# A change to a kernel

A Trainium2 kernel in Tile. Each change is traced through the code before it is run; then its result is given, and at the end why.

## The inputs

From the reference program:

~~~python
D_MODEL = 1024
BATCH = 1
SEQ = 512
DEPTH = 1
N_META = 16
EPS = 1e-6
ATT_HEADS = 8
ATT_HEAD_DIM = 64
ATT_WIDTH = ATT_HEADS * ATT_HEAD_DIM
Q_BLOCK = 128
HGRN_HEADS = 8
HGRN_K = 128
HGRN_V = 128
HGRN_KEY_WIDTH = HGRN_HEADS * HGRN_K
HGRN_WIDTH = HGRN_HEADS * HGRN_V
HGRN_CHUNK = 64
N_GROUPS = 4
EXPERTS_PER_GROUP = 8
N_EXPERTS = N_GROUPS * EXPERTS_PER_GROUP
TOP_K = 2
EXPERT_FF = 512
MOE_BLOCK = 128
IN_SIZES = (ATT_WIDTH, ATT_WIDTH, ATT_WIDTH, ATT_HEADS, HGRN_KEY_WIDTH, HGRN_KEY_WIDTH, HGRN_WIDTH, HGRN_WIDTH, D_MODEL, D_MODEL)
IN_WIDTH = sum(IN_SIZES)
kernel_name = 'hybrid_fox_hgrn2_hier_moe_block'
_drawn_inputs = setup_inputs
def setup_inputs(seed: int = 0) -> dict:
    key = jax.random.key(seed)
    ks = jax.random.split(key, 18)
    n = jax.random.normal
    f32 = jnp.float32
    return {
        'x': n(ks[0], (BATCH, SEQ, D_MODEL), f32),
        'meta_tokens': n(ks[1], (N_META, D_MODEL), f32),
        'norm_mix_w': 1.0 + 0.02 * n(ks[2], (DEPTH, D_MODEL), f32),
        'w_in': n(ks[3], (DEPTH, D_MODEL, IN_WIDTH), f32) * D_MODEL ** -0.5,
        'attn_forget_b': 3.0 + 0.5 * n(ks[4], (DEPTH, ATT_HEADS), f32),
        'hgrn_lb_logits': 0.1 * n(ks[5], (DEPTH + 1, HGRN_KEY_WIDTH), f32),
        'hgrn_norm_w': 1.0 + 0.02 * n(ks[6], (DEPTH, HGRN_V), f32),
        'w_attn_out': n(ks[7], (DEPTH, ATT_WIDTH, D_MODEL), f32) * ATT_WIDTH ** -0.5,
        'w_hgrn_out': n(ks[8], (DEPTH, HGRN_WIDTH, D_MODEL), f32) * HGRN_WIDTH ** -0.5,
        'w_o': n(ks[9], (DEPTH, D_MODEL, D_MODEL), f32) * D_MODEL ** -0.5,
        'norm_ffn_w': 1.0 + 0.02 * n(ks[10], (DEPTH, D_MODEL), f32),
        'w_router_group': n(ks[11], (DEPTH, D_MODEL, N_GROUPS), f32) * D_MODEL ** -0.5,
        'b_router_group': 0.01 * n(ks[12], (DEPTH, N_GROUPS), f32),
        'w_router_expert': n(ks[13], (DEPTH, D_MODEL, N_EXPERTS), f32) * D_MODEL ** -0.5,
        'b_router_expert': 0.01 * n(ks[14], (DEPTH, N_EXPERTS), f32),
        'w_expert_in': n(ks[15], (DEPTH, N_EXPERTS, D_MODEL, 2 * EXPERT_FF), f32) * D_MODEL ** -0.5,
        'w_expert_out': n(ks[16], (DEPTH, N_EXPERTS, EXPERT_FF, D_MODEL), f32) * EXPERT_FF ** -0.5,
        'norm_final_w': 1.0 + 0.02 * n(ks[17], (D_MODEL,), f32),
    }
def setup_inputs(seed=0):
    import zlib
    import numpy as np
    out = dict(_drawn_inputs(seed))
    spreads = {}
    factors = {'norm_mix_w': 2.969,
     'hgrn_norm_w': 16.431,
     'b_router_group': 26.597,
     'b_router_expert': 27.175,
     'norm_final_w': 8.239,
     'norm_ffn_w': 5.762}
    for name, (base, spread) in spreads.items():
        noise = np.random.default_rng([zlib.crc32(name.encode()), seed]).standard_normal(out[name].shape)
        drawn = base * np.exp(spread * noise) if base else spread * noise
        out[name] = jnp.asarray(drawn.astype(out[name].dtype))
    for name, factor in factors.items():
        out[name] = (out[name] * factor).astype(out[name].dtype)
    return out
~~~

## The kernel

This version passes the check below. Parts that the changes do not touch are left out, as marked.

~~~python
from contextlib import ExitStack
from itertools import chain
import numpy as np
import concourse.bass as bass
import concourse.tile as tile
from concourse import mybir
F32 = mybir.dt.float32
F32R = mybir.dt.float32r
BF16 = mybir.dt.bfloat16
I32 = mybir.dt.int32
U32 = mybir.dt.uint32
AF = mybir.ActivationFunctionType
ALU = mybir.AluOpType
AX = mybir.AxisListType
PSUM = bass.MemoryType.PSUM
M = 16
S = 512
L = M + S
D = 1024
KD = D // 128
NB = S // 128
EPS = 1e-6
NEG = -1.0e30
FAR = float(np.exp(25.0))
SLOT = 4 * L
SLOTS = 16
STREAM = 5
PIECES = 10
KEEP = 4
NP = 16
RING = 15
AHEAD = 2
class Stage:
    def __init__(self):
        self.side = []
    def add(self, gen):
        self.side.append(gen)
    def step(self, n=1):
        for _ in range(n):
            if not self.side:
                return
            try:
                next(self.side[0])
            except StopIteration:
                self.side.pop(0)
    def drain(self):
        while self.side:
            self.step()
def hybrid_block(tc, I, out, dbg=None):
    nc = tc.nc
    V, A, G, T = nc.vector, nc.scalar, nc.gpsimd, nc.tensor
    ctx = ExitStack()
    with ctx:
        sb = ctx.enter_context(tc.tile_pool(name="sb", bufs=1))
        ps = ctx.enter_context(tc.tile_pool(name="ps", bufs=1, space=PSUM))
        ctx.enter_context(tc.manual_schedule(engines={mybir.EngineType.SP}))
        def st(shape, dt=F32, tag=None, bufs=1, name=None):
            return sb.tile(shape, dt, tag=tag or name, bufs=bufs, name=name or tag)
        def slot(name, n=4, dt=F32, w=None, stream=False):
            t_ = sb.tile([128, SLOT], dt, tag="stream" if stream else "slot", bufs=STREAM if stream else SLOTS, name=name)
            w = w or {4: L, 2: 1024, 1: 2048}[n]
            return t_[:, :n * w].rearrange("p (n w) -> p n w", n=n)
        def piece(name, dt=F32, w=L, keep=False):
            return sb.tile([128, L], dt, tag="keep" if keep else "piece", bufs=KEEP if keep else PIECES, name=name)[:, :w]
        def bank(name, main=False):
            return ps.tile([128, 512], F32, tag="main" if main else "side", bufs=4, name=name)
        ident = st([128, 128], name="ident")
        io = piece("io", F32, 128)
        G.iota(io, pattern=[[1, 128]], base=0, channel_multiplier=-1, allow_small_or_imprecise_dtypes=True)
        V.tensor_scalar(ident, io, 0.0, None, op0=ALU.is_equal)
        mhalf = st([128, 8], name="mhalf")
        V.memset(mhalf, -0.5)
        ca, cc = slot("ca", 1)[:, 0], slot("cc", 1)[:, 0]
        used = {}
        def inside(c, n, dt=F32):
            o = used.get(id(c), 0)
            used[id(c)] = o + n
            return c[:, o:o + n].bitcast(dt)
        stage = Stage()
        state = {"n": 0}
        loads, tiles, made = [], [], {}
        def want(src, cols, parts):
            for o in parts:
                tiles.append((len(loads), o, min(parts[1] if len(parts) > 1 else cols, cols - o)))
            loads.append((src, cols))
        want(I["w_fa"], 1024, [0])
        for h in range(8):
            want(I["w_h"][2 * h], 2048, [0, 1024])
            want(I["w_h"][2 * h + 1], 2048, [0, 1024])
        for j in range(4):
            want(I["w_gh"][j], 2048, [0, 1024])
        for j in range(4):
            want(I["w_ho"][j], 2048, [0, 1024])
        for p in range(4):
            want(I["w_a"][p][:, :2048], 2048, [0, 1024])
            want(I["w_a"][p][:, 2048:], 1024, [0])
        for j in range(4):
            want(I["w_ga"][j], 2048, [0, 1024])
        for j in range(2):
            want(I["w_ao"][j], 2048, [0, 512, 1024, 1536])
        for n in range(2):
            for kk in range(2):
                want(I["w_o"][n, kk], 2048, [0, 1024])
        def fetch(i):
            if i < len(loads) and ("l", i) not in made:
                w = slot("w", 1, stream=True)[:, 0]
                nc.sync.dma_start(w[:, :loads[i][1]], loads[i][0])
                made["l", i] = w
        def cut(i):
            if i >= len(tiles) or ("s", i) in made:
                return
            li, o, c = tiles[i]
            fetch(li)
            w = made["l", li][:, o:o + c]
            ws = slot("ws", 2, F32R, stream=True)
            wh, wl = ws[:, 0, :c], ws[:, 1, :c]
            a = A.activation(wh, w, AF.Copy)
            b = V.tensor_tensor(wl, w, wh.bitcast(F32), op=ALU.subtract)
            if i < 2:
                tc.keep_in_program_order(a)
                tc.keep_in_program_order(b)
            made["s", i] = wh.rearrange("p (k c) -> p k c", c=128), wl.rearrange("p (k c) -> p k c", c=128)
        x2 = [slot(f"x{b}", 2) for b in range(2)]
        x = [x2[b // 2][:, b % 2] for b in range(NB)]
        xw = slot("xm", 2)
        xm = xw[:M, 0]
        nc.sync.dma_start(xm, I["meta"])
        nmw = xw[:, 1]
        nc.scalar.dma_start(nmw, I["norm_mix"].to_broadcast([128, D]))
        for b in range(NB):
            (nc.sync if b % 2 == 0 else nc.scalar).dma_start(x[b], I["x"][b * 128:(b + 1) * 128])
        fcol = st([128, 1], name="fcol")
        nc.sync.dma_start(fcol, I["fbias"])
        lbl = inside(cc, 16).rearrange("p (r h) -> p r h", r=2)
        nc.sync.dma_start(lbl, I["lbl"])
        hnw = st([128, 1], name="hnw")
        nc.sync.dma_start(hnw, I["hnw"])
        A.preload_act_table_set("natural_log_exp_and_others")
        uh = [slot(f"uh{i}", 4, F32R) for i in range(2)]
        ul = [slot(f"ul{i}", 4, F32R) for i in range(2)]
        def rms(src, n, scr):
            ss = st([128, 4], tag="ss", bufs=5, name="ss")
            for j in range(2):
                A.activation(scr[j], src[:, 512 * j:512 * j + 512], AF.Square, accum_out=ss[:n, j:j + 1])
            V.tensor_tensor(ss[:n, 2:3], ss[:n, 0:1], ss[:n, 1:2], op=ALU.add)
            V.tensor_scalar(ss[:n, 2:3], ss[:n, 2:3], 1.0 / D, EPS, op0=ALU.mult, op1=ALU.add)
            G.tensor_tensor(ss[:n, 3:4], ss[:n, 2:3], mhalf[:n, 0:1], op=ALU.pow)
            return ss[:n, 3:4]
        rows = {b: (M, xm, 0) if b < 0 else (128, x[b], M + 128 * b) for b in (0, 1, -1, 2, 3)}
        ys, rs_ = {}, {}
        for b, (n, src, c0) in rows.items():
            y = slot("y", 2)
            ys[b] = y[:, 0]
            G.tensor_tensor(ys[b][:n, 512:], src[:, 512:], nmw[:n, 512:], op=ALU.mult)
            rs_[b] = rms(src, n, [y[:n, 1, :512], y[:n, 1, 512:]])
        for b, (n, src, c0) in rows.items():
            y, r = ys[b], rs_[b]
            V.scalar_tensor_tensor(y[:n, :512], src[:, :512], r, nmw[:n, :512], op0=ALU.mult, op1=ALU.mult)
            A.activation(y[:n, 512:], y[:n, 512:], AF.Copy, scale=r)
            for i in range(2):
                pv = bank("pu").rearrange("p (k t) -> p k t", t=128)
                for k in range(4):
                    T.transpose(pv[:, k, :n], y[:n, 512 * i + 128 * k:512 * i + 128 * k + 128], ident[:n, :n])
                a, b_ = uh[i][:, :, c0:c0 + n], ul[i][:, :, c0:c0 + n]
                A.activation(a, pv[:, :, :n], AF.Copy)
                V.tensor_tensor(b_, pv[:, :, :n], a.bitcast(F32), op=ALU.subtract)
            if b == -1:
                cut(0)
        cut(0)
        cut(1)
        before = st([128, 128], BF16, name="before")
        V.tensor_scalar(before, io, 0.0, None, op0=ALU.is_gt)
        onesb = st([128, 128], BF16, name="onesb")
        V.memset(onesb, 1.0)
        ikey = st([128, 1], I32, name="ikey")
        for j in range(4):
            G.iota(ikey[32 * j:32 * j + 32], pattern=[[0, 1]], base=0, channel_multiplier=1)
        scr, scri = piece("scr"), piece("scri", I32)
        iq = scri[:, 0:32]
        G.iota(iq, pattern=[[1, 32]], base=0, channel_multiplier=0)
        key, keyi = scr[:, 320:328], scri[:, 192:200]
        qry = scr[:, 0:160].rearrange("p (j t) -> p j t", j=5)
        qryi = scri[:, 32:192].rearrange("p (j t) -> p j t", j=5)
        for j, sh in enumerate((0, 2, 3, 4, 5)):
            V.tensor_scalar(keyi[:, j:j + 1], ikey, sh, None, op0=ALU.logical_shift_right)
            V.tensor_copy(key[:, j:j + 1], keyi[:, j:j + 1])
            V.tensor_scalar(qryi[:, j], iq, sh, None, op0=ALU.logical_shift_right)
            V.tensor_copy(qry[:, j], qryi[:, j])
        mk = scr[:, 160:320].rearrange("p (j t) -> p j t", j=5)
        V.tensor_scalar(mk[:, 0], qry[:, 0], key[:, 0:1], None, op0=ALU.is_ge)
        V.tensor_scalar(mk[:, 1], qry[:, 1], key[:, 1:2], None, op0=ALU.is_equal)
        V.tensor_tensor(mk[:, 0], mk[:, 0], mk[:, 1], op=ALU.mult)
        for j in (1, 2, 3):
            V.tensor_scalar(mk[:, j], qry[:, j], key[:, j:j + 1], None, op0=ALU.is_gt)
            V.tensor_scalar(mk[:, 4], qry[:, j + 1], key[:, j + 1:j + 2], None, op0=ALU.is_equal)
            V.tensor_tensor(mk[:, j], mk[:, j], mk[:, 4], op=ALU.mult)
        m4c = inside(ca, 32 * NB, I32).rearrange("p (c t) -> p c t", c=NB)
        V.tensor_copy(m4c, mk[:, 0:1].to_broadcast([128, NB, 32]))
        mx_ = {}
        for j, w in ((1, 4), (2, 8), (3, 16)):
            mx_[w] = inside(ca, 16 * NB, I32).rearrange("p (c t) -> p c t", c=NB)
            V.tensor_copy(mx_[w].rearrange("p c (a t) -> p c a t", t=w),
                          mk[:, j].rearrange("p (a t) -> p a t", t=2 * w)[:, None, :, w:].to_broadcast([128, NB, 16 // w, w]))
        sel = inside(cc, 512, BF16).rearrange("p (h t) -> p h t", h=8)
        V.tensor_scalar(sel, qry[:, 0, 0:8, None].to_broadcast([128, 8, 128]), key[:, 0:1], -1.0,
                        op0=ALU.is_equal, op1=ALU.mult)
        identb = inside(cc, 64, BF16)
        V.tensor_copy(identb, ident)
        causal = inside(cc, 64, BF16)
        V.tensor_scalar(causal, io, 0.0, NEG, op0=ALU.is_gt, op1=ALU.mult)
        reset = inside(cc, L)
        V.memset(reset, 1.0)
        V.memset(reset[:, M:].rearrange("p (c t) -> p c t", c=NB)[:, :, 0:1], 0.0)
        zero1 = st([128, 1], name="zero1")
        V.memset(zero1, 0.0)
        def weights():
            i = state["n"]
            state["n"] += 1
            fetch(tiles[i][0])
            cut(i)
            if i + 1 < len(tiles):
                for j in range(AHEAD + 1):
                    fetch(tiles[i + 1][0] + j)
                cut(i + 1)
            return made.pop(("s", i))
        def mm3(p, wh, wl, mh, ml, nk, apart=False):
            for ii in ([[i] for i in range(len(p))] if apart else [range(len(p))]):
                for k in range(nk):
                    for j, (a, m) in enumerate(((wh, mh), (wh, ml), (wl, mh))):
                        for i in ii:
                            T.matmul(p[i], a[:, k], m(k, i), start=(k == 0 and j == 0), stop=(k == nk - 1 and j == 2))
                    stage.step()
        def proj(full):
            wh, wl = weights()
            if full:
                p = [bank("pj", True), bank("pk", True)]
                mm3([a[:, 0:264] for a in p], wh, wl, lambda k, i: uh[k // 4][:, k % 4, 264 * i:264 * i + 264],
                    lambda k, i: ul[k // 4][:, k % 4, 264 * i:264 * i + 264], KD, state["n"] <= 3)
                return [a[:, 0:264] for a in p]
            p = bank("pj", True)
            mm3([p], wh, wl, lambda k, i: uh[k // 4][:, k % 4, M:], lambda k, i: ul[k // 4][:, k % 4, M:], KD)
            return p
        def logistic(dst, src, floor=False):
            o = 0
            for p in src:
                A.activation(dst[:, o:o + p.shape[-1]], p, AF.Exp, scale=-1.0)
                o += p.shape[-1]
            V.tensor_scalar(dst, dst, FAR if floor else 2.0**63, None, op0=ALU.min)
            A.activation(dst, dst, AF.Ln, bias=1.0)
            A.activation(dst, dst, AF.Exp, scale=-1.0)
        def both(f, dst, src):
            for i in range(2):
                f(dst[:, 264 * i:264 * i + 264], src[i])
        pf = proj(True)
        fz = slot("fz")
        z, az, cf, t2 = (fz[:96, j] for j in range(4))
        both(lambda o, i_: V.tensor_scalar(o, i_[:96], fcol[:96], None, op0=ALU.add), z, pf)
        V.scalar_tensor_tensor(az, z, -1.0, z, op0=ALU.mult, op1=ALU.min)
        A.activation(az, az, AF.Exp)
        A.activation(az, az, AF.Ln, bias=1.0)
        V.scalar_tensor_tensor(z, z, 0.0, az, op0=ALU.min, op1=ALU.subtract)
        V.tensor_tensor_scan(cf, zero1[:96].to_broadcast([96, L]), z, 0.0, op0=ALU.add, op1=ALU.add)
        cb = inside(cc, L // 2, BF16)
        V.memset(cb, 0.0)
        V.tensor_copy(cb[0:96], cf)
        V.tensor_tensor(t2, cf, cb[0:96], op=ALU.subtract)
        V.tensor_copy(cb[32:64], t2[32:64])
        V.tensor_copy(cb[64:96], t2[64:96])
        V.tensor_tensor(t2[64:96], t2[64:96], cb[64:96], op=ALU.subtract)
        V.tensor_copy(cb[64:96], t2[64:96])
        if dbg:
            nc.sync.dma_start(dbg["c"], cf[0:8])
        lb = inside(cc, 32).rearrange("p (r h) -> p r h", r=4)
        V.tensor_tensor(lb[:, 2], lbl[:, 0], lbl[:, 1], op=ALU.max)
        for r in range(2):
            V.tensor_tensor(lb[:, r], lbl[:, r], lb[:, 2], op=ALU.subtract)
            A.activation(lb[:, r], lb[:, r], AF.Exp)
        V.tensor_tensor(lb[:, 2], lb[:, 0], lb[:, 1], op=ALU.add)
        V.reciprocal(lb[:, 3], lb[:, 2])
        V.tensor_tensor(lb[:, 0], lb[:, 0], lb[:, 3], op=ALU.mult)
        V.tensor_scalar(lb[:, 1], lb[:, 0], -1.0, 1.0, op0=ALU.mult, op1=ALU.add)
        ohT_h = [slot(f"ohh{i}", 4, F32R, S) for i in range(2)]
        ohT_l = [slot(f"ohl{i}", 4, F32R, S) for i in range(2)]
        sT = [inside(ca, S).rearrange("p (c t) -> p c t", c=NB) for i in range(2)]
        sD = [inside(ca, S // 4).rearrange("p (c t) -> p c t", c=NB) for i in range(2)]
        kt = inside(ca, 384).rearrange("p (c t) -> p c t", t=128)
        for i in range(2):
            V.memset(sT[i], 0.0)
            V.memset(sD[i], 0.0)
        mt_ = inside(cc, 256)[:M]
        LEV = (64, 32, 16, 8, 4)
        def hgrn(h, f, b, q, v, g, kd, qe):
            br = b[:, M:]
            def by(ap, w):
                return ap.rearrange("p (c t) -> p c t", t=w)
            ea, eb = slot("ea", 4, F32, S), slot("eb", 4, F32, S)
            fs = slot("fs", 4, F32, S)
            lev = [ea[:, 0], ea[:, 1], ea[:, 2], ea[:, 3], fs[:, 0]]
            qdg, kdg = eb[:, 0], eb[:, 2]
            vt, ss = (by(fs[:, j], 128) for j in (2, 3))
            pv = bank("pv")
            for c in range(NB):
                T.transpose(pv[:, 128 * c:128 * c + 128], v[:, M + 128 * c:M + 128 * c + 128], ident)
            A.activation(vt.rearrange("p c t -> p (c t)"), pv, AF.Copy)
            V.tensor_tensor(by(eb[:, 1], 128), by(br, 128)[:, :, 127:128].to_broadcast([128, 4, 128]), by(br, 128),
                            op=ALU.subtract)
            A.activation(eb[:, 1], eb[:, 1], AF.Exp)
            em = st([128, M], tag="em", bufs=2, name="em")
            A.activation(em, b[:, 0:M], AF.Exp, scale=-1.0, bias=b[:, M - 1:M])
            yield
            def levels(js):
                for j in js:
                    w = LEV[j]
                    n = S // (2 * w)
                    e, bb = by(lev[j], 2 * w), by(br, 2 * w)
                    an = bb[:, :, w - 1:w].to_broadcast([128, n, w])
                    V.tensor_tensor(e[:, :, :w], an, bb[:, :, :w], op=ALU.subtract)
                    V.tensor_tensor(e[:, :, w:], bb[:, :, w:], an, op=ALU.subtract)
# ... lines 319 to 413 left out
            V.tensor_scalar(rs[:, 1], rs[:, 0], 1.0 / 128, EPS, op0=ALU.mult, op1=ALU.add)
            G.tensor_tensor(rs[:, 2], rs[:, 1], mhalf[:, 0:4], op=ALU.pow)
            V.tensor_tensor(on.rearrange("p (c t) -> p c t", t=128), po.rearrange("p (c t) -> p c t", t=128),
                            rs[:, 2, :, None].to_broadcast([128, 4, 128]), op=ALU.mult)
            for _ in range(6):
                yield
# ... lines 420 to 423 left out
            V.scalar_tensor_tensor(oo, pt, hnw, g, op0=ALU.mult, op1=ALU.mult)
            A.activation(ohT_h[h // 4][:, h % 4], oo, AF.Copy)
            V.tensor_tensor(ohT_l[h // 4][:, h % 4], oo, ohT_h[h // 4][:, h % 4].bitcast(F32), op=ALU.subtract)
            yield
        for h in range(8):
            pf = proj(True)
            f, v, b, kd = (piece(n_, keep=n_ in "fv") for n_ in ("f", "v", "b", "kd"))
            q, g, qe = (piece(n_, F32, S) for n_ in ("q", "g", "qe"))
            logistic(f, pf, True)
            pi = proj(True)
            both(lambda o, i_: A.activation(o, i_, AF.Copy), v, pi)
            V.tensor_scalar(f, f, lb[:, 1, h:h + 1], lb[:, 0, h:h + 1], op0=ALU.mult, op1=ALU.add)
            A.activation(b, f, AF.Ln)
            V.tensor_tensor_scan(b, reset, b, 0.0, op0=ALU.mult, op1=ALU.add)
            V.tensor_scalar(f, f, -1.0, 1.0, op0=ALU.mult, op1=ALU.add)
            pq = proj(False)
            A.activation(q, pq, AF.Copy, scale=128 ** -0.5)
            pg = proj(False)
            logistic(g, [pg])
            stage.add(hgrn(h, f, b, q, v, g, kd, qe))
        mix = [slot(f"mix{i}", 4, F32, S) for i in range(2)]
        for d in range(KD):
            pg = proj(False)
            logistic(mix[d // 4][:, d % 4], [pg])
        stage.drain()
        if dbg:
            for i in range(2):
                nc.sync.dma_start(dbg["ohn"][i], ohT_h[i].bitcast(F32))
        for d in range(KD):
            wh, wl = weights()
            p = bank("py", True)
            mm3([p], wh, wl, lambda k, i: ohT_h[k // 4][:, k % 4], lambda k, i: ohT_l[k // 4][:, k % 4], KD)
            V.tensor_tensor(mix[d // 4][:, d % 4], p, mix[d // 4][:, d % 4], op=ALU.mult)
        oaT_h, oaT_l = slot("oah", 4, F32R, S), slot("oal", 4, F32R, S)
        def attend(pr, q, k, v):
            pa = slot("pa")
            pe, vt = pa[:, 0:3], pa[:, 3, :S].rearrange("p (c t) -> p c t", t=128)
            pv = bank("pv")
            for c in range(NB):
                T.transpose(pv[:, 128 * c:128 * c + 128], v[:, M + 128 * c:M + 128 * c + 128], ident)
            A.activation(vt.rearrange("p c t -> p (c t)"), pv, AF.Copy)
            yield
            pm = bank("pm")
            T.transpose(pm[:M, 0:128], v[:, 0:M], ident)
            vm = mt_[:, 128 * (pr % 2):128 * (pr % 2) + 128]
            V.tensor_copy(vm, pm[:M, :128])
            yield
            hd = [slice(64 * h, 64 * h + 64) for h in range(2)]
            pt_ = [slot("pt", 1)[:, 0] for _ in range(2)]
            pts = [p[:, 0:1664] for p in pt_]
            META = (1664, 1792, 1920, 896)
            def turned(i, ps_):
                pm = bank("ptm")
                for h in range(2):
                    pt = bank("ptr")
                    for c in range(i + 1):
                        T.transpose(pt[:, 128 * c:128 * c + 128], ps_[h][:, M + 128 * c:M + 128 * c + 128], ident)
                    T.transpose(pm[:M, 128 * h:128 * h + 128], ps_[h][:, 0:M], ident)
                    dst = bass.AP(pts[h].tensor, pts[h].offset + 128 * i, [list(pts[h].ap[0]), [384, i + 1], [1, 128]])
                    V.tensor_copy(dst, pt[:, :128 * (i + 1)].rearrange("p (c t) -> p c t", t=128))
                    V.tensor_copy(pt_[h][:M, META[i]:META[i] + 128], pm[:M, 128 * h:128 * h + 128])
                    yield
            tr = iter(())
            for i in range(NB):
                P = M + 128 * i
                qt = [q[hd[h], 128 * i:128 * i + 128] for h in range(2)]
                sp = [bank("s") for _ in range(2)]
                if i < 3:
                    parts = [[(sp[h], 0, P + 128)] for h in range(2)]
                else:
                    parts = [[(sp[h], 0, P), (bank("s2"), P, 128)] for h in range(2)]
                for j in range(len(parts[0])):
                    for h in range(2):
                        p_, k0, n = parts[h][j]
                        T.matmul(p_[:, :n], qt[h], k[hd[h], k0:k0 + n], start=True, stop=False)
                    for h in range(2):
                        p_, k0, n = parts[h][j]
                        T.matmul(p_[:, :n], sel[:, 2 * pr + h], cb[:, k0:k0 + n], start=False, stop=(k0 + n <= P))
                        if k0 + n > P:
                            T.matmul(p_[:, n - 128:n], identb, causal, start=False, stop=True)
                yield
                ps_ = [pe[:, (2 * i + h) % 3] for h in range(2)]
                for h in range(2):
                    mx = st([128, 8], tag="mx", bufs=4, name="mx")
                    for jj, (p_, k0, n) in enumerate(parts[h]):
                        V.tensor_reduce(mx[:, jj:jj + 1], p_[:, :n], axis=AX.X, op=ALU.max, negate=True)
                    if i == 3:
                        V.tensor_tensor(mx[:, 0:1], mx[:, 0:1], mx[:, 1:2], op=ALU.min)
                    for jj, (p_, k0, n) in enumerate(parts[h]):
                        A.activation(ps_[h][:, k0:k0 + n], p_[:, :n], AF.Exp, bias=mx[:, 0:1],
                                     accum_out=mx[:, 2 + jj:3 + jj])
                    if i == 3:
# ... lines 516 to 525 left out
            for c in range(NB):
                for h in range(2):
                    T.matmul(po[hd[h], 128 * c:], vt[:, c, hd[h]], pt_[h][:, 512 * c:384 * c + 512],
                             start=(c == 0), stop=(c == NB - 1))
                if c == 0:
                    for (o, c0, n) in ((META[0], 0, 384), (META[3], 384, 128)):
                        for h in range(2):
                            T.matmul(po[hd[h], c0:c0 + n], vm[:, hd[h]], pt_[h][:M, o:o + n], start=False, stop=False)
                yield
            A.activation(oaT_h[:, pr], po, AF.Copy)
            V.tensor_tensor(oaT_l[:, pr], po, oaT_h[:, pr].bitcast(F32), op=ALU.subtract)
            yield
        for pr in range(4):
            pk = proj(True)
            k_, v_, q_ = piece("k"), piece("v"), piece("q", F32, S)
            both(lambda o, i_: A.activation(o, i_, AF.Copy), k_, pk)
            pq = proj(False)
            A.activation(q_, pq, AF.Copy, scale=0.125)
            pv_ = proj(True)
            both(lambda o, i_: A.activation(o, i_, AF.Copy), v_, pv_)
            stage.add(attend(pr, q_, k_, v_))
        ga = [piece(f"ga{d}", F32, S, d < KEEP) for d in range(KD)]
        for d in range(KD):
            pg = proj(False)
            logistic(ga[d], [pg])
        stage.drain()
        if dbg:
            nc.sync.dma_start(dbg["oa"], oaT_h.bitcast(F32))
        mhl = [slot(f"mhl{b}", 2, F32R) for b in range(NB)]
        mixh, mixl = ([m[:, j].rearrange("p (d t) -> p d t", d=KD) for m in mhl] for j in range(2))
        for d in range(KD):
            wh, wl = weights()
            p = bank("py", True)
            mm3([p], wh, wl, lambda k, i: oaT_h[:, k], lambda k, i: oaT_l[:, k], 4)
            g, t = ga[d], mix[d // 4][:, d % 4]
            V.tensor_tensor(g, p, g, op=ALU.mult)
            V.tensor_tensor(t, t, g, op=ALU.add)
            for b in range(NB):
                tt = t[:, 128 * b:128 * b + 128]
                A.activation(mixh[b][:, d], tt, AF.Copy)
                V.tensor_tensor(mixl[b][:, d], tt, mixh[b][:, d].bitcast(F32), op=ALU.subtract)
        if dbg:
            for b in range(NB):
                nc.sync.dma_start(dbg["mixed"][b], mixh[b].bitcast(F32))
        nffn = [piece(f"nffn{n}", F32, S, True) for n in range(2)]
        for n in range(2):
            nc.sync.dma_start(nffn[n], I["norm_ffn"][:, 512 * n:512 * n + 512].to_broadcast([128, 512]))
        wbr = piece("wbr", keep=True)
        wr, br = wbr[:, :36 * KD].rearrange("p (k c) -> p k c", c=36), wbr[:, 36 * KD:36 * KD + 36]
        nc.sync.dma_start(wr, I["w_rt"])
        nc.sync.dma_start(br, I["b_rt"].to_broadcast([128, 36]))
        iota32 = st([128, 32], name="iota32")
        G.iota(iota32, pattern=[[1, 32]], base=0, channel_multiplier=0, allow_small_or_imprecise_dtypes=True)
        iota1 = st([128, 64], name="iota1")
        G.iota(iota1, pattern=[[1, 64]], base=1, channel_multiplier=0, allow_small_or_imprecise_dtypes=True)
        vh, vl = [], []
        rm = st([128, NB, 32], name="rm")
        ob = st([128, NB, 32], BF16, name="ob")
        gate = st([128, NB, 16], name="gate")
        extra = st([128, 2, 32], name="extra")
        extrai = st([128, 33], I32, name="extrai")
        yv, vT, sqs = {}, {}, {}
        def half(tb, n):
            c = slice(512 * n, 512 * n + 512)
            y, t = piece(f"y{n}", F32, S), piece(f"vT{n}", F32, S)
            if n == 0:
                sqs[tb] = st([128, 4], tag="sqs", bufs=4, name="sqs")
# ... lines 593 to 633 left out
        def rank(tb):
            pr = bank("prk")
            for j in range(tb):
                T.matmul(pr[:, :32], onesb, ob[:, j], start=(j == 0), stop=False)
            T.matmul(pr[:, :32], before, ob[:, tb], start=(tb == 0), stop=True)
            V.scalar_tensor_tensor(rm[:, tb], pr[:, :32], 1.0, ob[:, tb], op0=ALU.add, op1=ALU.mult)
# ... lines 640 to 662 left out
        def count():
            pc = bank("pcn")
            for j in range(NB):
                T.matmul(pc[:, :32], onesb, ob[:, j], start=(j == 0), stop=(j == NB - 1))
            V.tensor_scalar(extra[:, 0], pc[:, :32], 64.0, None, op0=ALU.is_gt)
            for j in range(1, NB):
                V.scalar_tensor_tensor(extra[:, 0], pc[:, :32], 64.0 + 128 * j, extra[:, 0], op0=ALU.is_gt, op1=ALU.add)
            V.tensor_reduce(extra[:, 1, 0:1], extra[:, 0], axis=AX.X, op=ALU.add)
            V.tensor_copy(extrai[:, 0:32], extra[:, 0])
            V.tensor_copy(extrai[:, 32:33], extra[:, 1, 0:1])
        chunks = {}
        def ahead(i):
            if i < 12 * NP and i not in chunks:
                w = slot("ch", 1, stream=i % RING >= RING - STREAM)[:, 0]
                for h in ([slice(0, 1024), slice(1024, 2048)] if i == 12 * NP - 1 else [slice(0, 2048)]):
                    nc.sync.dma_start(w[:, h], I["w_e"][i][:, h])
                chunks[i] = w
        def chunk(i):
            ahead(i)
            for j in range(i + 1, i + RING):
                ahead(j)
            return chunks.pop(i)
        J = {}
        def place(p, tb):
            if p not in J:
                J[p] = [piece("P", F32R, S, True).rearrange("p (b t) -> p b t", b=NB)]
            V.tensor_tensor(J[p][0][:, tb].rearrange("p (e s) -> p e s", e=2), iota1[:, None, :].to_broadcast([128, 2, 64]),
                            rm[:, tb].rearrange("p (e j) -> p e j", e=2)[:, :, p:p + 1].to_broadcast([128, 2, 64]),
                            op=ALU.is_equal)
        def places(p):
            J[p] = [piece("P", F32R, S, True).rearrange("p (b t) -> p b t", b=NB)]
            V.tensor_tensor(J[p][0].rearrange("p b (e s) -> p b e s", e=2),
                            iota1[:, None, None, :].to_broadcast([128, NB, 2, 64]),
                            rm.rearrange("p b (e j) -> p b e j", e=2)[:, :, :, p:p + 1].to_broadcast([128, NB, 2, 64]),
                            op=ALU.is_equal)
        def collect(p, tbs, main=False):
            if tbs[0] == 0:
                J[p].append([bank("pg", main) for _ in range(2)])
# ... lines 701 to 710 left out
        EARLY = 2
        for n in range(2):
            def part(p, tb, k, ab):
                cc = slice(512 * (k % 2), 512 * (k % 2) + 512)
                a, b_ = (z_.rearrange("p k c -> p (k c)")[:, cc] for z_ in ab)
                mh, ml = mixh[tb][:, k], mixl[tb][:, k]
                T.matmul(p, mh, a, start=(k == 0), stop=False)
                T.matmul(p, ml, a, start=False, stop=False)
                T.matmul(p, mh, b_, start=False, stop=(k == KD - 1))
            def add(p, tb):
                c = slice(512 * n, 512 * n + 512)
                V.tensor_tensor(x[tb][:, c], p, x[tb][:, c], op=ALU.add)
# ... lines 723 to 760 left out
        def turn(p):
# ... lines 762 to 771 left out
            PT = piece("PT", F32R, S, True)
# ... lines 773 to 789 left out
        def second(p):
# ... lines 791 to 800 left out
            py = [bank("pye", True) for _ in range(2)]
            def multiply(n, kk):
                w = chunk(12 * p + 8 + 2 * n + kk)
                for k in (2 * kk, 2 * kk + 1):
                    for e in range(2):
                        r = slice(64 * e, 64 * e + 64)
                        c = 1024 * (k % 2) + 512 * e
                        T.matmul(py[n][r], hs[2][:, 128 * k + 64 * e:128 * k + 64 * e + 64], w[:, c:c + 512],
                                 start=(k == 0), stop=(k == 3))
            def split(n):
                A.activation(yh[n], py[n], AF.Copy)
                V.tensor_tensor(yl[n], py[n], yh[n].bitcast(F32), op=ALU.subtract)
# ... lines 813 to 840 left out
        def scatter(p, n):
            PT, yh, yl = J[p]
            c = slice(512 * n, 512 * n + 512)
            for tb in range(NB):
                po = bank("pout")
                T.matmul(po, PT[:, tb], yh[n], start=True, stop=False)
                T.matmul(po, PT[:, tb], yl[n], start=False, stop=True)
                V.scalar_tensor_tensor(x[tb][:, c], po, gate[:, tb, p:p + 1], x[tb][:, c], op0=ALU.mult, op1=ALU.add)
                yield
        fin = {}
        def squares(tb, n):
            c = slice(512 * n, 512 * n + 512)
            if n == 0:
                fin[tb] = st([128, 4], tag="sqs", bufs=4, name="sqs"), [piece(f"o{j}", F32, S) for j in range(2)]
            ss, o = fin[tb]
            if n:
                G.tensor_tensor(o[1], x[tb][:, c], nfin[1], op=ALU.mult)
            A.activation(o[0], x[tb][:, c], AF.Square, accum_out=ss[:, n:n + 1])
        def scale(tb):
            ss = fin[tb][0]
            V.tensor_tensor(ss[:, 2:3], ss[:, 0:1], ss[:, 1:2], op=ALU.add)
            V.tensor_scalar(ss[:, 2:3], ss[:, 2:3], 1.0 / D, EPS, op0=ALU.mult, op1=ALU.add)
            G.tensor_tensor(ss[:, 3:4], ss[:, 2:3], mhalf[:, 0:1], op=ALU.pow)
        def finish(tb):
            ss, o = fin[tb]
            A.activation(o[1], o[1], AF.Copy, scale=ss[:, 3:4])
            V.scalar_tensor_tensor(o[0], x[tb][:, :512], ss[:, 3:4], nfin[0], op0=ALU.mult, op1=ALU.mult)
            for j in range(2):
                nc.sync.dma_start(out[128 * tb:128 * tb + 128, 512 * j:512 * j + 512], o[j])
# ... lines 870 to 887 left out
        with tc.If(nc.values_load(extrai[0:1, 32:33], min_val=0, max_val=16) > 0):
# ... lines 889 to 892 left out
            for half in range(2):
                with tc.For_i(0, 16) as p:
# ... lines 895 to 898 left out
                    with tc.For_i(0, nb):
                        P_ = piece("Px", F32R, S, True).rearrange("p (b t) -> p b t", b=NB)
# ... lines 901 to 903 left out
                        PT = piece("PTx", F32R, S, True).rearrange("p (b t) -> p b t", b=NB)
# ... lines 905 to 936 left out
                        for n in range(2):
                            for k in range(4):
                                w = slot("wx", 2)[:, 0, :512]
                                c = 1024 * (k % 2) + 512 * half
                                nc.sync.dma_start(w, I["w_e"][bass.ds(12 * p + 8 + 2 * n + k // 2, 1), :, c:c + 512]
                                                  .rearrange("o p c -> (o p) c"))
                                T.matmul(py[n], hs[2][:, 128 * k:128 * k + 128], w, start=(k == 0), stop=(k == 3))
                        yh, yl = piece("yhx", F32R, S), piece("ylx", F32R, S)
                        for n in range(2):
                            A.activation(yh, py[n], AF.Copy)
                            V.tensor_tensor(yl, py[n], yh.bitcast(F32), op=ALU.subtract)
                            c = slice(512 * n, 512 * n + 512)
                            for tb in range(NB):
                                po = bank("pox")
                                T.matmul(po, PT[:, tb], yh, start=True, stop=False)
                                T.matmul(po, PT[:, tb], yl, start=False, stop=True)
                                V.scalar_tensor_tensor(x[tb][:, c], po, gcol[:, tb:tb + 1], x[tb][:, c],
                                                       op0=ALU.mult, op1=ALU.add)
            nfin = [piece(f"nfin{n}", F32, S, True) for n in range(2)]
            for n in range(2):
                nc.sync.dma_start(nfin[n], I["norm_fin"][:, 512 * n:512 * n + 512].to_broadcast([128, 512]))
            for tb in range(NB):
                for n in range(2):
                    squares(tb, n)
                scale(tb)
                finish(tb)
def lay_out(i):
    f = np.ascontiguousarray
    w = i["w_in"][0]
    o = np.cumsum([0, 512, 512, 512, 8, 1024, 1024, 1024, 1024, 1024, 1024])
    def tiles(m):
        k, c = m.shape
        return m.reshape(k // 128, 128, c // 128, 128).transpose(2, 1, 0, 3).reshape(c // 128, 128, k)
    qa, ka, va, fa, qh, fh, ih, gh, ga, gt = (w[:, o[j]:o[j + 1]] for j in range(10))
    a = {"x": i["x"][0], "meta": i["meta_tokens"], "norm_mix": i["norm_mix_w"]}
    wf = np.zeros((1024, 128), w.dtype)
    fb = np.zeros((128, 1), w.dtype)
    for j in range(3):
        wf[:, 32 * j:32 * j + 8] = fa
        fb[32 * j:32 * j + 8, 0] = i["attn_forget_b"][0]
    a["w_fa"], a["fbias"] = tiles(wf)[0], fb
    a["lbl"] = i["hgrn_lb_logits"].reshape(2, 8, 128).transpose(2, 0, 1)
    a["hnw"] = i["hgrn_norm_w"].reshape(128, 1)
    tf, ti, tq, tg = tiles(fh), tiles(ih), tiles(qh), tiles(gh)
    a["w_h"] = np.stack([np.concatenate([tf, ti], 2), np.concatenate([tq, tg], 2)], 1).reshape(16, 128, 2048)
    def pairs(m, n=2):
        t = tiles(m)
        return t.reshape(8 // n, n, 128, -1).transpose(0, 2, 1, 3).reshape(8 // n, 128, -1)
    a["w_gh"], a["w_ho"], a["w_ga"] = pairs(gt), pairs(i["w_hgrn_out"][0]), pairs(ga)
    a["w_a"] = np.concatenate([tiles(ka), tiles(qa), tiles(va)], 2)
    a["w_ao"] = pairs(i["w_attn_out"][0], 4)
    a["w_o"] = i["w_o"][0].reshape(2, 4, 128, 2, 512).transpose(3, 0, 2, 1, 4).reshape(2, 2, 128, 2048)
    a["norm_ffn"], a["norm_fin"] = i["norm_ffn_w"], i["norm_final_w"].reshape(1, 1024)
    a["w_rt"] = np.concatenate([i["w_router_group"][0], i["w_router_expert"][0]], 1).reshape(8, 128, 36).transpose(1, 0, 2)
    a["b_rt"] = np.concatenate([i["b_router_group"], i["b_router_expert"]], 1)
    wi = i["w_expert_in"][0].reshape(2, 16, 8, 128, 1024).transpose(1, 2, 3, 0, 4)
    wo = i["w_expert_out"][0].reshape(2, 16, 2, 2, 128, 2, 512).transpose(1, 5, 2, 4, 3, 0, 6)
    a["w_e"] = np.concatenate([wi.reshape(16, 8, 128, 2048), wo.reshape(16, 4, 128, 2048)], 1).reshape(192, 128, 2048)
    return {k: f(v) for k, v in a.items()}
def kernel(**inputs):
    import concourse.bacc as bacc
    from concourse.bass_utils import run_bass_kernel_spmd
    nc = bacc.Bacc("TRN2", target_bir_lowering=False, num_devices=1)
    arrays = lay_out({k: np.asarray(v) for k, v in inputs.items()})
    ins = {k: nc.dram_tensor(k, a.shape, mybir.dt.from_np(a.dtype), kind="ExternalInput").ap() for k, a in arrays.items()}
    out = nc.dram_tensor("out", (1, S, D), F32, kind="ExternalOutput").ap()
    with tile.TileContext(nc) as tc:
        hybrid_block(tc, ins, out.rearrange("b s d -> (b s) d"))
    r = run_bass_kernel_spmd(nc, [arrays], core_ids=[0])
    return r.results[0]["out"]
~~~

## The check

Each version is built for the chip and then run in the instruction-level simulator with its race detector on. The run must end, and the outputs must be finite and agree with the reference within bounds. A version can fail by a data race, a semaphore race, a deadlock, NaN or inf, wrong values, a read of memory that it has not written, or a refusal by the build. The simulator fills memory that was never written with NaN and refuses most reads of bytes that still belong to an earlier tile. Tile gives a tile its slot at its first write; tiles of one tag take their slots in the order in which the code first writes them, while other ready work may be reordered; a deadlock over slots is found when the kernel is built.

## Change 1, to the kernel above

~~~diff
--- before.py
+++ after.py
@@ -83,7 +83,7 @@
             for o in parts:
                 tiles.append((len(loads), o, min(parts[1] if len(parts) > 1 else cols, cols - o)))
             loads.append((src, cols))
-        want(I["w_fa"], 1024, [0])
+        want(I["w_fa"], 256, [0])
         for h in range(8):
             want(I["w_h"][2 * h], 2048, [0, 1024])
             want(I["w_h"][2 * h + 1], 2048, [0, 1024])
@@ -119,7 +119,7 @@
             if i < 2:
                 tc.keep_in_program_order(a)
                 tc.keep_in_program_order(b)
-            made["s", i] = wh.rearrange("p (k c) -> p k c", c=128), wl.rearrange("p (k c) -> p k c", c=128)
+            made["s", i] = [m.rearrange("p (k c) -> p k c", c=128 if c > 256 else 32) for m in (wh, wl)]
         x2 = [slot(f"x{b}", 2) for b in range(2)]
         x = [x2[b // 2][:, b % 2] for b in range(NB)]
         xw = slot("xm", 2)
@@ -129,7 +129,7 @@
         nc.scalar.dma_start(nmw, I["norm_mix"].to_broadcast([128, D]))
         for b in range(NB):
             (nc.sync if b % 2 == 0 else nc.scalar).dma_start(x[b], I["x"][b * 128:(b + 1) * 128])
-        fcol = st([128, 1], name="fcol")
+        fcol = st([8, 1], name="fcol")
         nc.sync.dma_start(fcol, I["fbias"])
         lbl = inside(cc, 16).rearrange("p (r h) -> p r h", r=2)
         nc.sync.dma_start(lbl, I["lbl"])
@@ -151,12 +151,11 @@
         for b, (n, src, c0) in rows.items():
             y = slot("y", 2)
             ys[b] = y[:, 0]
-            G.tensor_tensor(ys[b][:n, 512:], src[:, 512:], nmw[:n, 512:], op=ALU.mult)
             rs_[b] = rms(src, n, [y[:n, 1, :512], y[:n, 1, 512:]])
         for b, (n, src, c0) in rows.items():
             y, r = ys[b], rs_[b]
-            V.scalar_tensor_tensor(y[:n, :512], src[:, :512], r, nmw[:n, :512], op0=ALU.mult, op1=ALU.mult)
-            A.activation(y[:n, 512:], y[:n, 512:], AF.Copy, scale=r)
+            for c in (slice(0, 512), slice(512, 1024)):
+                V.scalar_tensor_tensor(y[:n, c], src[:, c], r, nmw[:n, c], op0=ALU.mult, op1=ALU.mult)
             for i in range(2):
                 pv = bank("pu").rearrange("p (k t) -> p k t", t=128)
                 for k in range(4):
@@ -201,9 +200,6 @@
             mx_[w] = inside(ca, 16 * NB, I32).rearrange("p (c t) -> p c t", c=NB)
             V.tensor_copy(mx_[w].rearrange("p c (a t) -> p c a t", t=w),
                           mk[:, j].rearrange("p (a t) -> p a t", t=2 * w)[:, None, :, w:].to_broadcast([128, NB, 16 // w, w]))
-        sel = inside(cc, 512, BF16).rearrange("p (h t) -> p h t", h=8)
-        V.tensor_scalar(sel, qry[:, 0, 0:8, None].to_broadcast([128, 8, 128]), key[:, 0:1], -1.0,
-                        op0=ALU.is_equal, op1=ALU.mult)
         identb = inside(cc, 64, BF16)
         V.tensor_copy(identb, ident)
         causal = inside(cc, 64, BF16)
@@ -233,7 +229,8 @@
         def proj(full):
             wh, wl = weights()
             if full:
-                p = [bank("pj", True), bank("pk", True)]
+                n = wh.shape[-1]
+                p = [bank("pj", True)[:n], bank("pk", True)[:n]]
                 mm3([a[:, 0:264] for a in p], wh, wl, lambda k, i: uh[k // 4][:, k % 4, 264 * i:264 * i + 264],
                     lambda k, i: ul[k // 4][:, k % 4, 264 * i:264 * i + 264], KD, state["n"] <= 3)
                 return [a[:, 0:264] for a in p]
@@ -253,21 +250,16 @@
                 f(dst[:, 264 * i:264 * i + 264], src[i])
         pf = proj(True)
         fz = slot("fz")
-        z, az, cf, t2 = (fz[:96, j] for j in range(4))
-        both(lambda o, i_: V.tensor_scalar(o, i_[:96], fcol[:96], None, op0=ALU.add), z, pf)
+        z, az, cf, t2 = (fz[:8, j] for j in range(4))
+        both(lambda o, i_: V.tensor_scalar(o, i_[:8], fcol, None, op0=ALU.add), z, pf)
         V.scalar_tensor_tensor(az, z, -1.0, z, op0=ALU.mult, op1=ALU.min)
         A.activation(az, az, AF.Exp)
         A.activation(az, az, AF.Ln, bias=1.0)
         V.scalar_tensor_tensor(z, z, 0.0, az, op0=ALU.min, op1=ALU.subtract)
-        V.tensor_tensor_scan(cf, zero1[:96].to_broadcast([96, L]), z, 0.0, op0=ALU.add, op1=ALU.add)
-        cb = inside(cc, L // 2, BF16)
-        V.memset(cb, 0.0)
-        V.tensor_copy(cb[0:96], cf)
-        V.tensor_tensor(t2, cf, cb[0:96], op=ALU.subtract)
-        V.tensor_copy(cb[32:64], t2[32:64])
-        V.tensor_copy(cb[64:96], t2[64:96])
-        V.tensor_tensor(t2[64:96], t2[64:96], cb[64:96], op=ALU.subtract)
-        V.tensor_copy(cb[64:96], t2[64:96])
+        V.tensor_tensor_scan(cf, zero1[:8].to_broadcast([8, L]), z, 0.0, op0=ALU.add, op1=ALU.add)
+        chl = inside(cc, 2 * L, F32R).rearrange("p (j t) -> p j t", j=2)[0:8]
+        V.tensor_copy(chl[:, 0], cf)
+        V.tensor_tensor(chl[:, 1], cf, chl[:, 0].bitcast(F32), op=ALU.subtract)
         if dbg:
             nc.sync.dma_start(dbg["c"], cf[0:8])
         lb = inside(cc, 32).rearrange("p (r h) -> p r h", r=4)
@@ -455,7 +447,7 @@
             mm3([p], wh, wl, lambda k, i: ohT_h[k // 4][:, k % 4], lambda k, i: ohT_l[k // 4][:, k % 4], KD)
             V.tensor_tensor(mix[d // 4][:, d % 4], p, mix[d // 4][:, d % 4], op=ALU.mult)
         oaT_h, oaT_l = slot("oah", 4, F32R, S), slot("oal", 4, F32R, S)
-        def attend(pr, q, k, v):
+        def attend(pr, X, Y, v):
             pa = slot("pa")
             pe, vt = pa[:, 0:3], pa[:, 3, :S].rearrange("p (c t) -> p c t", t=128)
             pv = bank("pv")
@@ -486,7 +478,7 @@
             tr = iter(())
             for i in range(NB):
                 P = M + 128 * i
-                qt = [q[hd[h], 128 * i:128 * i + 128] for h in range(2)]
+                r = slice(128 * i, 128 * i + 128)
                 sp = [bank("s") for _ in range(2)]
                 if i < 3:
                     parts = [[(sp[h], 0, P + 128)] for h in range(2)]
@@ -495,10 +487,9 @@
                 for j in range(len(parts[0])):
                     for h in range(2):
                         p_, k0, n = parts[h][j]
-                        T.matmul(p_[:, :n], qt[h], k[hd[h], k0:k0 + n], start=True, stop=False)
-                    for h in range(2):
-                        p_, k0, n = parts[h][j]
-                        T.matmul(p_[:, :n], sel[:, 2 * pr + h], cb[:, k0:k0 + n], start=False, stop=(k0 + n <= P))
+                        kk = slice(k0, k0 + n)
+                        T.matmul(p_[:, :n], X[h][0][:, r], Y[:, 2 * h, kk], start=True, stop=False)
+                        T.matmul(p_[:, :n], X[h][1][0:66, r], Y[0:66, 2 * h + 1, kk], start=False, stop=(k0 + n <= P))
                         if k0 + n > P:
                             T.matmul(p_[:, n - 128:n], identb, causal, start=False, stop=True)
                 yield
@@ -537,13 +528,27 @@
             yield
         for pr in range(4):
             pk = proj(True)
-            k_, v_, q_ = piece("k"), piece("v"), piece("q", F32, S)
-            both(lambda o, i_: A.activation(o, i_, AF.Copy), k_, pk)
+            Y = slot("Y", 4, F32R)
+            X = [[piece(f"X{h}{j}", F32R, S) for j in range(2)] for h in range(2)]
+            for h in range(2):
+                r = slice(64 * h, 64 * h + 64)
+                nc.gpsimd.dma_start(Y[64:66, 2 * h + 1], chl[2 * pr + h:2 * pr + h + 1])
+                V.tensor_scalar(X[h][1][64:66], mhalf[64:66, 0:1].to_broadcast([2, S]), 2.0, None, op0=ALU.mult)
+                both(lambda o, i_: A.activation(o, i_[r], AF.Copy), Y[0:64, 2 * h], pk)
+                for i in range(2):
+                    o = slice(264 * i, 264 * i + 264)
+                    V.tensor_tensor(Y[0:64, 2 * h + 1, o], pk[i][r], Y[0:64, 2 * h, o].bitcast(F32), op=ALU.subtract)
+                G.tensor_copy(Y[64:128, 2 * h], Y[0:64, 2 * h].bitcast(F32))
             pq = proj(False)
-            A.activation(q_, pq, AF.Copy, scale=0.125)
+            for h in range(2):
+                r = slice(64 * h, 64 * h + 64)
+                A.activation(X[h][0][0:64], pq[r], AF.Copy, scale=0.125)
+                V.scalar_tensor_tensor(X[h][0][64:128], pq[r], 0.125, X[h][0][0:64].bitcast(F32), op0=ALU.mult, op1=ALU.subtract)
+                G.tensor_copy(X[h][1][0:64], X[h][0][0:64].bitcast(F32))
             pv_ = proj(True)
+            v_ = piece("v")
             both(lambda o, i_: A.activation(o, i_, AF.Copy), v_, pv_)
-            stage.add(attend(pr, q_, k_, v_))
+            stage.add(attend(pr, X, Y, v_))
         ga = [piece(f"ga{d}", F32, S, d < KEEP) for d in range(KD)]
         for d in range(KD):
             pg = proj(False)
@@ -969,12 +974,9 @@
         return m.reshape(k // 128, 128, c // 128, 128).transpose(2, 1, 0, 3).reshape(c // 128, 128, k)
     qa, ka, va, fa, qh, fh, ih, gh, ga, gt = (w[:, o[j]:o[j + 1]] for j in range(10))
     a = {"x": i["x"][0], "meta": i["meta_tokens"], "norm_mix": i["norm_mix_w"]}
-    wf = np.zeros((1024, 128), w.dtype)
-    fb = np.zeros((128, 1), w.dtype)
-    for j in range(3):
-        wf[:, 32 * j:32 * j + 8] = fa
-        fb[32 * j:32 * j + 8, 0] = i["attn_forget_b"][0]
-    a["w_fa"], a["fbias"] = tiles(wf)[0], fb
+    wf = np.zeros((8, 128, 32), w.dtype)
+    wf[:, :, :8] = fa.reshape(8, 128, 8)
+    a["w_fa"], a["fbias"] = wf.transpose(1, 0, 2).reshape(128, 256), i["attn_forget_b"].reshape(8, 1)
     a["lbl"] = i["hgrn_lb_logits"].reshape(2, 8, 128).transpose(2, 0, 1)
     a["hnw"] = i["hgrn_norm_w"].reshape(128, 1)
     tf, ti, tq, tg = tiles(fh), tiles(ih), tiles(qh), tiles(gh)
~~~

### Trace

1. Hunks in order.
   - `want(I["w_fa"], 256, [0])`: first load is 256 columns.
   - `cut`: regroups by 128, or by 32 when c is at most 256; `made` holds a list.
   - `fcol`: [8, 1].
   - Norm: the Pool multiply and ACT scale are gone; two DVE operations per block.
   - `sel` removed from `cc`.
   - `proj(True)`: banks cut to `[:n]`.
   - Forget gate: 8 partitions; `cb` replaced by `chl`, 2·L words of `cc`, F32R.
   - `attend(pr, X, Y, v)`: scores from two F32R matmuls.
   - Pair loop: Y from tag `slot`, four X from tag `piece`, a Pool-queue DMA, Pool copies.
   - `lay_out`: `w_fa` [128, 256], `fbias` [8, 1].

2. Does the first tile still line up? `want` gives `tiles[0]` = (0, 0, 256), and `fetch` loads `w[:, :256]`. `wf` is (8, 128, 32), transposed to (128, 8, 32), so column 32k+c is contraction block k. `cut` yields [128, 8, 32] and `a[:, k]` is a [128, 32] stationary. Other widths are 1024, or 512 for `w_ao`, both above 256, so they keep 128. `wh.shape[-1]` is 32, output [32, 264], of which `i_[:8]` is read. Columns 8 to 31 are zeros, not unwritten. Closed by `wf[:, :, :8] = fa.reshape(8, 128, 8)`.

3. Norm. `rms` now makes the first write of y, into `y[:n, 1]`; both halves of `y[:n, 0]` are written by the slice loop before `T.transpose` reads them. The two tensor inputs of each DVE operation start at partition 0. It closes.

4. Does `cc` still hold everything? Capacity is 2048 words, the width of `slot("cc", 1)`. Before: 16 + 512 + 64 + 64 + 528 + 264 + 32 + 256 = 1736. Now: 16 + 64 + 64 + 528 + 1056 + 32 + 256 = 2016. That leaves 32 words on the printed calls.

5. Gate values. z, az, cf are [8, L]; `fcol` is [8, 1]; `zero1[:8]` broadcasts to [8, L]. `chl[:, 0]` is cf rounded to F32R and `chl[:, 1]` the remainder, all from partition 0. The old three bf16 parts become two F32R parts.

6. Score algebra, h = 1. `Y[0:64, 2]` is kh and `Y[64:128, 2]` a copy of kh. `X[h][0]` is qh in rows 0:64 and ql in 64:128, so matmul one gives qh·kh + ql·kh. `X[h][1][0:64]` is qh with rows 64:66 at -0.5·2 = -1; `Y[0:66, 3]` is kl then the two parts of c. Matmul two gives qh·kl - c. `sel` also carried -1. Only ql·kl is dropped. Contraction sizes are 128 and 66.

7. Is every operand byte written? X0 rows 0:64 by ACT, 64:128 by DVE; X1 rows 0:64 by Pool, 64:66 by DVE; Y[2h] 0:64 by ACT in two 264-column halves, 64:128 by Pool; Y[2h+1] 0:64 by DVE, 64:66 by DMA. Rows 66:128 of the odd planes stay unwritten, and the slices `[0:66, ...]` exclude them.

8. Operand rules. Pool touches only SBUF: its copies read Y and X, not `pk`. The DVE subtract reads one PSUM and one SBUF input. The hazard the Trainium skill describes for VectorE is two SBUF tensor inputs starting in different quadrants, so PSUM start 64 beside SBUF start 0 is outside it. Starts are 0 or 64.

9. The DMA: `nc.gpsimd.dma_start(Y[64:66, 2 * h + 1], chl[2 * pr + h:2 * pr + h + 1])`. Source [1, 2, 528], destination [2, 528], 1056 elements on both sides and in the same order. The destination moves partitions in dim 0; the source's steps stay within one partition. The Trainium skill says a float32r destination counts as a cast, and casting DMAs belong to the GpSimd queue, the one used. Whether the builder compares ranks is not shown; this remains a small risk.

10. Tag `piece`, 10 buffers. Each pair takes four X and one v. Pairs 0 and 1 take ten; pair 2's first X needs a release. v0 is finished after the early transposes, and X of pair 0 after the i = 3 scores. `attend` takes no piece in the printed lines, so that wait has no return edge. Closed.

11. Tag `slot`, 16 buffers. Held through the attention: x 2, ca, cc, uh 2, ul 2, mix 2, oah, oal, making 12. The four ohT slots are finished by the `w_ho` loop. One `attend` needs pa and two pt, and now Y: 16 exactly. Y for pair 1 is a seventeenth. Can the wait become a cycle? If Y1 is first written after both pt tiles of `attend(0)`, it waits for Y0, which frees after the i = 3 scores; `attend(0)` then needs no new slot for those scores. If Y1 came before the second pt, that pt would wait on Y0 while the `side` banks still to be copied into it stay held ahead of Y0's later reads: a cycle.

12. Count the steps. Y1's first write follows `pk = proj(True)` of pair 1, that is eight steps of `attend(0)`. Steps 1 and 2 are vt and vm, step 3 the scores of i = 0. The pe index `(2 * i + h) % 3` gives i = 0: 0, 1; i = 1: 2, 0; i = 2: 1, 2. So `turned(0)` must turn head 0 before i = 1 overwrites plane 0, and head 1 before i = 2 overwrites plane 1. Step 8 reaches about i = 1. The exact yields are in lines left out, so this is only consistent with both pt tiles preceding Y1, not proven.

13. Does the phase drift? One pair gives 8 + 8 + 8 = 24 steps. Printed yields of `attend` itself: 2, then 4 for scores, 4 in the c loop, 1 at the end: 11, plus the ending step, 12, plus the unseen ones and those of `turned` that reach the stage. Up to 24 the generator ends before the next is added, so Y2 and Y3 meet the same phase of eight steps. A longer one would put Y2 earlier in `attend(1)`. No printed line shows that.

14. While Y1 waits, its two `main` banks stay held. `attend` draws on `side` banks, and its ready matmuls may go ahead of the blocked projection. SP alone has a manual order; it loads weights under tag `stream`. The new DMA is on the Pool queue. No edge returns to Y1.

15. Weighing. Values, written rows and `cc` space close on printed lines. The riskiest new access is the first write of Y in `slot`, closed only by the order of step 12 as far as visible; a deadlock at build is the main alternative, then a refusal of the DMA or an F32R operand. The forecast is a pass with moderate confidence.

Verdict before the run: it passes the check (chance of passing: 64 in 100).

### Result

The version passed the check.

## Why change 1 passed

A near version was refused by the build:

~~~text
AssertionError: tensor_scalar partition size mismatch: AP[0] has 96 partitions, AP[1] has 8 partitions
  line 1008, in kernel: hybrid_block(tc, ins, out.rearrange("b s d -> (b s) d"))
  line 253, in hybrid_block: both(lambda o, i_: V.tensor_scalar(o, i_[:8], fcol[:8], None, op0=ALU.add), z, pf)
  line 249, in both: f(dst[:, 264 * i:264 * i + 264], src[i])
  line 253, in <lambda>: both(lambda o, i_: V.tensor_scalar(o, i_[:8], fcol[:8], None, op0=ALU.add), z, pf)
~~~

From that version to this one (the hunks that bear on the fault; 6 others are left out):

~~~diff
--- before.py
+++ after.py
@@ -250,6 +251,6 @@
         pf = proj(True)
         fz = slot("fz")
-        z, az, cf, t2 = (fz[:96, j] for j in range(4))
-        both(lambda o, i_: V.tensor_scalar(o, i_[:8], fcol[:8], None, op0=ALU.add), z, pf)
+        z, az, cf, t2 = (fz[:8, j] for j in range(4))
+        both(lambda o, i_: V.tensor_scalar(o, i_[:8], fcol, None, op0=ALU.add), z, pf)
         V.scalar_tensor_tensor(az, z, -1.0, z, op0=ALU.mult, op1=ALU.min)
         A.activation(az, az, AF.Exp)
~~~

The forget-gate chain is where it broke in the near version. There `z, az, cf, t2 = (fz[:96, j] for j in range(4))` stayed at 96 partitions while the add already read `i_[:8]` and `fcol[:8]`. The build refused it: "AP[0] has 96 partitions, AP[1] has 8 partitions". AP[0] must be the output slice of `z`, the only operand with 96 partitions; AP[1] is the `pf` slice or `fcol[:8]`, which both have 8.

The rule comes from the message: the operands of `tensor_scalar` must agree in partition count. This version keeps it with `fz[:8, j]`, so output, PSUM input and `fcol` all have 8 rows. The same line also serves the later `zero1[:8].to_broadcast([8, L])` scan and the `chl` writes. With 96 rows the scan would disagree as well (not run). A refused build gives no program, so nothing reached a chip.

The other risks hold on printed lines. `cc` uses 2016 of 2048 words. `Y[0:66, ...]` excludes the unwritten rows. The DMA with a float32r destination goes by `nc.gpsimd.dma_start`, which the Trainium skill's DMA page requires for a cast. Pair 1's Y, which the trace counts as a seventeenth `slot` buffer, rests on lines that are partly left out; the passing build shows no deadlock there.

The trace in hindsight. The forecast was right. Step 5 decided the near version's fault: "z, az, cf are [8, L]; `fcol` is [8, 1]", with `i_[:8]` from step 2. It lists the shapes without stating that the counts must agree.

Step 11 is not borne out by the printed lines: it counts `ca` among the slots held through the attention, but the views of `ca` (`m4c`, `mx_`, `sT`, `sD`, `kt`) are all made before `hgrn`, and no printed line of the attention uses one. Without `ca`, and without oah and oal, which are first written at the end of `attend(0)`, 9 held slots plus four make 13, and pair 1's Y is at most the fourteenth, which need not wait. Recounted: `cc` 1736 before and 2016 now on the printed calls; 24 steps per pair; 11 printed yields of `attend` itself plus the ending step make 12.

Steps 12 and 13 rest on left-out lines and say so; step 10's "no return edge" covers only printed lines of `attend`. The pass settles two doubts: the builder accepts the [1, 2, 528] to [2, 528] DMA, and pair 1's Y, whether or not it waits for a slot, forms no cycle.

To carry over. When a change narrows the partitions of an operand, check that the output view and every input of the same instruction, and of the chain that follows, were narrowed to the same count.
